# A change to a kernel

A Trainium2 kernel in raw Bass. Each change is traced through the code before it is run; then its result is given, and at the end why.

## The inputs

From the reference program:

~~~python
D_MODEL = 1024
BATCH = 1
SEQ = 256
DEPTH = 2
N_A = DEPTH // 2
N_B = DEPTH - N_A
CONV_W = 3
N_HEADS = 8
HEAD_DIM = D_MODEL // N_HEADS
BLOCK = 256
TOPK = 3
Q_CHUNK = 32
ROT_DIM = HEAD_DIM // 4
ROPE_THETA = 500000.0
MEM_LEN = 256
MEM_HEADS = 4
MEM_HEAD_DIM = D_MODEL // MEM_HEADS
D_FF = ((8 * D_MODEL + 3 * 256 - 1) // (3 * 256)) * 256
EPS = 1e-6
DEPTH_2 = 1
DN_HEADS = 8
DN_HEAD_DIM = 128
DN_WIDTH = DN_HEADS * DN_HEAD_DIM
CONV_K = 5
CHUNK = 64
MLA_HEADS = 8
Q_LORA = 512
KV_LORA = 256
NOPE_DIM = 128
ROPE_DIM = 64
V_DIM = 128
QK_DIM = NOPE_DIM + ROPE_DIM
MLA_WIDTH = MLA_HEADS * V_DIM
ROPE_THETA_2 = 10000.0
Q_BLOCK = 128
N_EXPERTS = 16
CAPACITY_FACTOR = 2
D_EXPERT = 1024
N_BRANCHES = 2
N_MOD = 6
IN_SPLITS = (3 * DN_WIDTH,
             DN_WIDTH,
             2 * DN_HEADS,
             2 * DN_HEADS,
             Q_LORA,
             KV_LORA,
             ROPE_DIM,
             N_BRANCHES * D_MODEL)
N_IN = sum(IN_SPLITS)
def setup_inputs(seed=0):
    out = dict(first_inputs(seed))
    for name, value in second_inputs(seed + 1).items():
        if name != "x":
            out[name + "_2"] = value
    return out
def setup_inputs(seed=0):
    import zlib
    import numpy as np
    out = dict(_drawn_inputs(seed))
    spreads = {}
    factors = {'norm_mem': 8.0,
     'norm_memkv': 8.0,
     'norm_ffn': 3.278,
     'norm_final': 2.714,
     'kv_norm': 8.0,
     'b_mod_2': 4.165,
     'g_mix_2': 5.612,
     'a_log_2': 2.745,
     'dn_o_gain_2': 8.0,
     'q_gain_2': 8.0,
     'w_uq_2': 3.131,
     'kv_gain_2': 8.0,
     'g_ffn_2': 5.005}
    for name, (base, spread) in spreads.items():
        noise = np.random.default_rng([zlib.crc32(name.encode()), seed]).standard_normal(out[name].shape)
        drawn = base * np.exp(spread * noise) if base else spread * noise
        out[name] = __import__('jax').numpy.asarray(drawn.astype(out[name].dtype))
    for name, factor in factors.items():
        out[name] = (out[name] * factor).astype(out[name].dtype)
    return out
~~~

## The kernel

This version passes the check below. Parts that the changes do not touch are left out, as marked.

~~~python
import math
import concourse.bass as bass
import numpy as np
from concourse import mybir
ALU = mybir.AluOpType
ACT = mybir.ActivationFunctionType
F32 = mybir.dt.float32
F32R = mybir.dt.float32r
I32 = mybir.dt.int32
AX_X = mybir.AxisListType.X
P = 128
EPS = 1e-6
# ... lines 13 to 18 left out
D = 1024
KT = D // P
# ... lines 21 to 42 left out
    def do(self, fn, *after):
        self.n += 1
        def run(e):
            for sem, value in after:
                e.wait_ge(sem, value)
            fn(e).then_inc(self.sem, 1)
        self.ops.append(run)
        return (self.sem, self.n)
# ... lines 51 to 59 left out
    def link_but_one(self, ins, last=False):
# ... lines 61 to 64 left out
def build(nc, A, out):
    sbuf_at = {}
    top = [0]
    def place(name, shape, dt, offset=None):
        size = 4 * int(np.prod(shape[1:]))
        if offset is None:
            offset = top[0]
            top[0] += (size + 31) // 32 * 32
        sbuf_at[name] = offset
        return nc.alloc_sbuf_tensor_at(name, list(shape), dt, offset=BASE + offset)
    BASE = (nc.sbuf_base + 63) // 64 * 64
    S = {n: nc.alloc_semaphore(n) for n in (
        "pe_done", "act_done", "dve_done", "pool_done", "sp_done",
        "pe_chain", "act_chain", "dve_chain", "pool_chain",
        "hi_ready", "lo_ready", "chunk_used", "act_evac", "dve_evac")}
# ... lines 80 to 85 left out
    bank = [nc.alloc_psum_tensor(f"bank{b}", [P, BANK], F32) for b in range(8)]
    G = bank[:4]
    X = bank[4:]
# ... lines 89 to 96 left out
    ident = place("ident", [P, P], F32)
    ones = place("ones", [P, P], F32)
    vcol = place("vcol", [P, 256], F32)
    small = place("small", [P, 192], F32)
# ... lines 101 to 109 left out
    F0 = top[0]
# ... lines 111 to 115 left out
        bank = 0
# ... lines 117 to 153 left out
        (dst, src), = parts
# ... lines 155 to 190 left out
    def gemm(n, source, pe_chunk, act_chunk=None, dve_chunk=None, ready=(), act_ready=(),
# ... lines 192 to 199 left out
        st.bank = (b0 + n) % RING
# ... lines 201 to 230 left out
        def runner(split, chunk, waits, sem, evbase, links, chain):
            def run(e):
                def one(c, u):
                    splits(e, c, u, split)
                    if chunk is not None:
                        if isinstance(c, int) and c == 0:
                            for s_, v_ in waits:
                                e.wait_ge(s_, v_)
# ... lines 239 to 242 left out
                if chunk is not None and n >= 2 * RING:
                    for s_, v_ in waits:
                        e.wait_ge(s_, v_)
# ... lines 246 to 290 left out
                        wait_tile(e, k)
                    xs = slice(t * P, (t + 1) * P)
                    w0, w1 = whi[slot][:, k * width:(k + 1) * width], wlo[slot][:, k * width:(k + 1) * width]
                    e.matmul(dst, bh[:, k, xs], w0, start=(k == 0), stop=False)
                    e.matmul(dst, bh[:, k, xs], w1, start=False, stop=False)
                    ins = e.matmul(dst, bl[:, k, xs], w0, start=False, stop=(k == kts - 1))
            return ins
        return chunk
    def copy_fm(dst):
        flat = dst.rearrange("p k t -> p (k t)")
        return lambda e, c, u, ch: e.activation(flat[:, bass.ds(c * BANK, BANK)], G[u][:, :], ACT.Copy)
    def copy_tm(dst, width=256, first=0):
        return lambda e, c, u, ch: e.activation(
            dst[:, :, bass.ds(first + c * width, width)],
            G[u][:, 0:TT * width].rearrange("p (t n) -> p t n", t=TT), ACT.Copy)
    def add_tm(dst, width=256):
        def chunk(e, c, u, ch):
            d = dst[:, :, bass.ds(c * width, width)]
            return e.tensor_tensor(d, d, G[u][:, :].rearrange("p (t n) -> p t n", t=TT), ALU.add)
        return chunk
    VROWS = [("norm_mix", 16), ("norm_mem", 16), ("norm_memkv", 16), ("norm_ffn", 16),
             ("kv_norm", 8), ("conv_w", 24), ("g_mix_2", 8), ("g_ffn_2", 8), ("q_gain_2", 4),
             ("kv_gain_2", 2), ("dn_o_gain_2", 1), ("c_2", 8)]
    vat, r = {}, 0
    for n_, k_ in VROWS:
        vat[n_] = r
# ... lines 317 to 322 stand in the diff
    x_in = nc.alloc_semaphore("x_in")
    pos_in = nc.alloc_semaphore("positions_in")
    pos_i = place("pos_i", [ROPE_2, 2, SEQ], I32, offset=sbuf_at["a_hi"])
    pos_f = place("pos_f", [ROPE_2, 2, SEQ], F32, offset=sbuf_at["a_hi"] + 2048)
    ang = place("ang", [ROPE_2, 8, SEQ], F32, offset=sbuf_at["a_hi"] + 4096)
    def load_x(e):
        e.dma_start(x[:, :, :], A["x"][0].rearrange("(t p) d -> p t d", p=P)).then_inc(x_in, 16)
    act.raw(load_x)
    def load_vectors(e):
        for n_, k_ in VROWS:
            src = A[n_]
            flat = src.rearrange(" ".join("abc"[:len(src.shape)]) + " -> (" + " ".join("abc"[:len(src.shape)]) + ")")
            e.dma_start(vrow[vat[n_]:vat[n_] + k_, 0, :], flat.rearrange("(k p) -> k p", p=P)).then_inc(misc, 16)
# ... lines 336 to 346 stand in the diff
    t_eps = pool.do(lambda e: e.memset(eps[:, 0:1], 128 * EPS), t)
    pool.do(lambda e: e.memset(ident[:, :], 0.0))
    pool.do(lambda e: e.memset(swap1[:, :], 0.0))
    t = pool.do(lambda e: e.memset(swap2[:, :], 0.0))
    t_id = pool.do(lambda e: e.affine_select(out=ident[:, :], in_=ident[:, :], compare_op=ALU.not_equal,
                                             fill=1.0, base=0, pattern=[[-1, P]], channel_multiplier=1), t)
    for sw, n_ in ((swap1, ROT), (swap2, ROPE_2)):
        t = pool.do(lambda e, sw=sw, n_=n_: e.affine_select(
            out=sw[:, :], in_=sw[:, :], compare_op=ALU.not_equal, fill=-1.0, base=-(n_ // 2),
            pattern=[[-1, n_]], channel_multiplier=1), t)
        t = pool.do(lambda e, sw=sw, n_=n_: e.affine_select(
            out=sw[:, :], in_=sw[:, :], compare_op=ALU.not_equal, fill=1.0, base=n_ // 2,
            pattern=[[-1, n_]], channel_multiplier=1), t)
    t_swap = t
    act.raw(lambda e: e.wait_ge(*t_nh))
    for n_ in range(4):
        act.raw(lambda e, n_=n_: e.activation(small[:, 160 + n_:161 + n_], neg_half[:, 0:1], ACT.Copy).then_inc(S["act_evac"], 1))
        act.raw(lambda e, n_=n_: e.activation(small[:, 164 + n_:165 + n_], neg_half[:, 0:1], ACT.Copy).then_inc(S["chunk_used"], 1))
        dve.raw(lambda e, n_=n_: e.memset(small[:, 168 + n_:169 + n_], 0.0).then_inc(S["dve_evac"], 1))
        dve.raw(lambda e, n_=n_: e.memset(small[:, 172 + n_:173 + n_], 0.0).then_inc(S["lo_ready"], 1))
    xfree = {0: None, 1: None, 2: None, 3: None}
    def w5col(w, k):
        return vcol[:, 128 + w * 24 + k:129 + w * 24 + k]
    slot_of = {"n": 0}
    def rstd_rows(src, ready, width, half=None, by_act=False):
        s0 = (slot_of["n"] % 8) * 8
        slot_of["n"] += 1
        ss, rs = small[:, s0:s0 + 2], small[:, s0 + 2:s0 + 4]
        a_ = dve.do(lambda e: e.tensor_tensor_reduce(
            out=xn[:, 0, 0:width], in0=src[:, 0, :], in1=src[:, 0, :], scale=1.0, scalar=0.0,
# ... lines 377 to 380 left out
        if by_act:
            yy = small[:, s0 + 4:s0 + 6]
# ... lines 383 to 390 left out
    def norm_rows(src, ready, half=None, by_act=False):
        rs, t = rstd_rows(src, ready, D, half, by_act)
        t0 = dve.do(lambda e: e.tensor_scalar(xn[:, 0, :], src[:, 0, :], rs[:, 0:1], None, ALU.mult), t)
        t1 = act.do(lambda e: e.activation(xn[:, 1, :], src[:, 1, :], ACT.Copy, scale=rs[:, 1:2]), t)
        return [t0, t1]
    def turn_rows(src, ready):
        toks = []
        for j in range(KT // 2):
            w = list(ready) + [t_id] + ([xfree[j]] if xfree[j] else [])
            for kk in range(2):
                for t_ in range(TT):
                    k = 2 * j + kk
                    tp = pe.do(lambda e, j=j, kk=kk, k=k, t_=t_: e.transpose(
                        X[j][:, kk * SEQ + t_ * P:kk * SEQ + (t_ + 1) * P],
                        src[:, t_, k * P:(k + 1) * P], ident[:, :]), *w)
# ... lines 406 to 408 left out
    def split_features(toks, gain, bias, free, also=(), into=None, behind=None, whole=None):
        tls = []
        to_hi, to_lo = into or (h_hi, h_lo)
        for j in range(KT // 2):
            tp = toks[j]
            if bias is None:
                pair = [(2 * j + kk, X[j][:, kk * SEQ:(kk + 1) * SEQ]) for kk in range(2)]
                for k, xj in pair:
                    th = act.do(lambda e, k=k, xj=xj: e.activation(to_hi[:, k, :], xj, ACT.Copy, scale=gain(k)),
# ... lines 418 to 427 left out
            for kk in range(2):
                k = 2 * j + kk
                if j % 2:
                    te = act.do(lambda e, j=j, kk=kk, k=k, xt=xt: e.activation(
                        xt[:, kk, :], X[j][:, kk * SEQ:(kk + 1) * SEQ], ACT.Identity, bias=bias(k), scale=gain(k)), tp, *also, *war)
                else:
                    te = dve.do(lambda e, j=j, kk=kk, k=k, xt=xt: e.tensor_scalar(
                        xt[:, kk, :], X[j][:, kk * SEQ:(kk + 1) * SEQ], gain(k), bias(k), ALU.mult, ALU.add), tp, *also, *war)
# ... lines 436 to 442 left out
    def norm_to_features(src, ready, gain, bias, free, vector=None, whole=None):
# ... lines 444 to 447 left out
        return split_features(turn_rows(xn, rows), gain, bias, free, whole=whole)
    def attention(heads, kts, scale, score, v, pbuf, ptbuf, ready, causal=None, free=(), vector=None, beside=None):
# ... lines 450 to 459 left out
        def softmax(h, ts):
            b = h % 2
            o = sc0 + b * 16
            mx, nb, den, rd = (small[:, o + 2 * q:o + 2 * q + 2] for q in range(4))
# ... lines 464 to 474 left out
            t = dve.do(lambda e: e.tensor_scalar(nb, mx, -scale, None, ALU.mult), t)
            for t_ in range(TT):
                te = act.do(lambda e, t_=t_: e.activation(
                    p3[:, t_, :], src[:, t_, :], ACT.Exp, bias=nb[:, t_:t_ + 1], scale=scale,
# ... lines 479 to 485 left out
        def turn(h, tp):
            b = h % 2
            w = [tp] + ([xfree[2]] if xfree[2] else []) + [t_id]
            for m in range(2):
                for t_ in range(TT):
                    tok = pe.do(lambda e, m=m, t_=t_, b=b: e.transpose(
                        X[2][:, m * SEQ + t_ * P:m * SEQ + (t_ + 1) * P],
                        pbuf[b][:, t_, m * P:(m + 1) * P], ident[:, :]), *w)
# ... lines 494 to 519 left out
        tp = softmax(0, ts)
# ... lines 521 to 529 left out
                beside[h]()
            tl = values(h, tc)
            tls += [tl] * kts
        tiles_of[tl] = tls
        xfree[0] = xfree[1] = t_soft[heads - 1]
        return tl
    xn_rope = place("xn_rope", [P, KT, SEQ], F32, offset=sbuf_at["xn"])
    qT = place("qT", [P, KT, SEQ], F32, offset=F0)
    kT = place("kT", [P, KT, SEQ], F32, offset=F0 + 8192)
    vv = place("vv", [P, TT, D], F32, offset=F0 + 16384)
    mem = place("mem", [P, TT, D], F32, offset=F0 + 24640)
    pb0 = place("pb0", [P, TT, SEQ], F32, offset=F0 + 32832)
    pb1 = place("pb1", [P, TT, SEQ], F32, offset=F0 + 34880)
    ptb = place("ptb", [P, 2, SEQ], F32, offset=F0 + 38976)
    ht_f = place("ht_f", [P, 2, 2, SEQ], F32, offset=F0 + 38976)
    bc_flat = place("bc_flat", [P, 2 * KT * SEQ], F32, offset=F0)
    bT = bc_flat[:, 0:KT * SEQ].rearrange("p (k t) -> p k t", k=KT)
    cT = bc_flat[:, KT * SEQ:2 * KT * SEQ].rearrange("p (k t) -> p k t", k=KT)
    PADZ = SEQ + CONV1 - 1
    zT = place("zT", [P, KT, PADZ], F32, offset=F0 + 16384)
    causal = place("causal", [P, TT, SEQ], F32, offset=F0 + 36928)
    silu_g = place("silu_g", [P, 2, SEQ], F32, offset=F0)
    prod_g = place("prod_g", [P, 2, SEQ], F32, offset=F0 + 2048)
    KEEP = F0 + 43072
    MW = D // 4
    cw = place("cw", [P, KT, 64], F32, offset=F0 + 41024)
# ... lines 556 to 561 stand in the diff
    MOD_ORDER = (1, 2, 3, 0, 4, 5)
    def mod_load(v_, j):
        n_ = MOD_ORDER.index(v_)
        def load(e):
            if n_:
                e.wait_ge(mod_used, 4 * (n_ - 1) + j + 1)
            e.dma_start(side[j][:, :, :], A["w_mod_2"][0].rearrange("(k p) n -> p k n", p=P)
                        [:, 2 * j:2 * j + 2, v_ * D:(v_ + 1) * D]).then_inc(side_in[j], 16)
        return load
    def modulate(v_, j):
        n_ = MOD_ORDER.index(v_)
        free = list(bank_free[3]) + [t_cw] if j == 0 else []
        def run_pe(e):
            for w in free:
                e.wait_ge(*w)
            e.wait_ge(side_in[j], 16 * (n_ + 1))
            for kk in range(2):
                for c in range(4):
                    ins = e.matmul(G[3][32 * c:32 * c + 32, 0:MW], cw[:, 2 * j + kk, 32 - v_:64 - v_],
                                   side[j][:, kk, c * MW:(c + 1) * MW], start=(j == 0 and kk == 0), stop=(j == 3 and kk == 1))
            ins.then_inc(mod_used, 1)
        pe.raw(run_pe)
        if j == 3:
            done = (mod_used, 4 * n_ + 4)
            if n_ == 0:
                t = dve.do(lambda e: e.tensor_copy(mrow[:, :], G[3][:, 0:MW]), done)
            else:
                t = dve.do(lambda e: e.tensor_tensor(mrow[:, :], mrow[:, :], G[3][:, 0:MW], ALU.add), done, t_mod["row"])
            bank_free[3] = [t]
            t_mod["row"] = t
    t_mod = {}
    mem_in = nc.alloc_semaphore("mem_in")
    def load_mem(e):
        e.dma_start(mem[:, :, :], A["mem"][0].rearrange("(t p) d -> p t d", p=P)).then_inc(mem_in, 16)
    act.raw(load_mem)
    t = pool.do(lambda e: e.memset(causal[:, :, :], 0.0))
    for t_ in range(TT):
        t = pool.do(lambda e, t_=t_: e.affine_select(
            out=causal[:, t_, :], in_=causal[:, t_, :], compare_op=ALU.is_ge, fill=-1e30,
            base=t_ * P, pattern=[[-1, SEQ]], channel_multiplier=1), t)
    t_causal = t
    turned = turn_rows(xn, norm_rows(x, [(x_in, 16)]))
# ... lines 604 to 612 stand in the diff
    t_cw = dve.do(lambda e: e.tensor_copy(cw[:, :, 32:33], csil[:, :].rearrange("p (k a) -> p k a", a=1)), t, t_cw0)
    t = t_swap
    for j in range(2):
        tp_ = pool.do(lambda e, j=j: e.tensor_copy(pos_f[:, j, :], pos_i[:, j, :]), (pos_in, 48))
        t = pool.do(lambda e, j=j: e.tensor_scalar(ang[:, 0, :], pos_f[:, j, :], invf[:, j:j + 1], None, ALU.mult), tp_, t)
        for q, shift in ((0, 0.25), (1, 0.0)):
            t = pool.do(lambda e, s_=shift: e.tensor_scalar(ang[:, 1, :], ang[:, 0, :], 1.0 / TWO_PI, s_, ALU.mult, ALU.add), t)
            t = pool.do(lambda e: e.tensor_scalar(ang[:, 2, :], ang[:, 1, :], ROUND, None, ALU.add), t)
            t = pool.do(lambda e: e.tensor_scalar(ang[:, 1, :], ang[:, 2, :], -ROUND, None, ALU.add), t)
            for part, (a_, b_) in zip((TP1, TP2, TP3), ((0, 2), (2, 3), (3, 2))):
                t = pool.do(lambda e, p_=part, b_=b_: e.tensor_scalar(ang[:, b_, :], ang[:, 1, :], -p_, None, ALU.mult), t)
                t = pool.do(lambda e, a_=a_, b_=b_: e.tensor_tensor(ang[:, b_, :], ang[:, b_, :], ang[:, a_, :], ALU.add), t)
            t = pool.do(lambda e, s_=shift: e.tensor_scalar(ang[:, 3, :], ang[:, 2, :], s_ * TWO_PI, 3.1415925, ALU.add, ALU.min), t)
            t = pool.do(lambda e, j=j, q=q: e.tensor_scalar(ang[:, 4 + 2 * j + q, :], ang[:, 3, :], -3.1415925, None, ALU.max), t)
    t_ang = t
    t_z0 = pool.do(lambda e: e.memset(zT[:, :, 0:CONV1 - 1], 0.0))
    W = A["conv_w_in"][0]
    def copy_bc(first):
        return lambda e, c, u, ch: e.activation(bc_flat[:, (first + c) * BANK:(first + c + 1) * BANK], G[u][:, :], ACT.Copy)
    gemm(4, cols(W), fm_chunk(h_hi, h_lo), act_chunk=copy_bc(0), ready=[th])
    mem_rows = norm_rows(mem, [(mem_in, 16), th], by_act=True)
    gemm(4, cols(W, first=D), fm_chunk(h_hi, h_lo), act_chunk=copy_bc(4))
    t_bc = act_evacs()
    for j, (tab, n_) in enumerate(((rope1, ROT), (rope2, ROPE_2))):
        for q in range(2):
            t_rope = act.do(lambda e, j=j, q=q, tab=tab, n_=n_: e.activation(tab[:, q, :], ang[0:n_, 4 + 2 * j + q, :], ACT.Sin), t_ang)
# ... lines 639 to 665 left out
    gemm(4, cols(A["mem_w_kv"][0]), fm_chunk(*h2), act_chunk=copy_fm(kT), ready=[t_memkv], act_ready=[t_conv_out],
         beside={j: mod_load(1, j) for j in range(4)})
    gemm(4, cols(A["conv_w_out"][0]), tm_chunk(a_hi, a_lo), dve_chunk=add_tm(x), ready=[t_conv_out])
    def mem_attention(l, features, into, key, vector):
        W = A["mem_w_kv"][l]
# ... lines 671 to 677 left out
        gemm(4, cols(A["mem_w_q"][l]), fm_chunk(*into), act_chunk=copy_fm(qT), ready=[tx], act_ready=[tx])
# ... lines 679 to 684 left out
        gemm(4, cols(A["mem_w_o"][l]), tm_chunk(a_hi, a_lo), dve_chunk=add_tm(x), ready=[to])
        for j in range(4):
            sp.raw(mod_load((2, 5)[l], j))
    def ffn(l, prepare=None, between=None):
        tx = norm_to_features(x, [dve_evacs()], lambda k: col("norm_ffn", 8 * l + k), None, [all_used()], vector=(2, 5)[l])
        prepared = prepare() if prepare else None
        W = A["ffn_w_gu"][l].rearrange("(k p) (h n) -> p k h n", p=P, h=2)
# ... lines 692 to 708 left out
        Wd = A["ffn_w_down"][l].rearrange("(c k p) n -> p c k n", p=P, k=2)
# ... lines 710 to 725 left out
    def down(n, source, beside):
# ... lines 727 to 754 left out
        done = {b: (down_bank, 3 * (n0 // 4) + i + 1) for i, b in enumerate(DOWN_BANKS[:3])}
# ... lines 756 to 800 left out
    gemm(4, cols(A["w_kv"]), fm_chunk(h_hi, h_lo), act_chunk=copy_fm(kT), ready=[th], act_ready=[th2])
    t1 = rope_fm(kT, KT, rope1, swap1, ROT, [act_evacs(), th2], xn_rope)
    rows = norm_rows(mem, [(mem_in, 16), t1])
    gemm(4, cols(A["w_kv"], first=D), tm_chunk(h_hi, h_lo), act_chunk=copy_tm(vv))
    t_memkv = split_features(turn_rows(xn, rows), lambda k: col("norm_memkv", 8 + k), None, [all_used()])
    gemm(4, cols(A["moba_w_q"][0]), fm_chunk(*h2), act_chunk=copy_fm(qT), ready=[th2], act_ready=[t_memkv],
# ... lines 807 to 809 left out
    gemm(4, cols(A["mem_w_kv"][1]), fm_chunk(h_hi, h_lo), act_chunk=lambda e, c, u, ch: e.activation(
# ... lines 811 to 815 left out
    gemm(4, cols(A["moba_w_o"][0]), tm_chunk(a_hi, a_lo), dve_chunk=add_tm(x), ready=[to])
# ... lines 817 to 820 left out
    gt = place("gt", [P, 2, D], F32, offset=F0)
    gtb = place("gtb", [P, 2, D], F32, offset=F0 + 24576)
    gfin = place("gfin", [P, D], F32, offset=F0 + 36928)
    mcol = place("mcol", [P, 4, KT], F32, offset=KEEP)
    dtb = place("dtb", [P, 2, 16], F32, offset=KEEP + 128)
    mexp = place("mexp", [P, D], F32, offset=F0 + 8192)
    sel = place("sel", [P, 2, P], F32, offset=F0 + 12288)
    srow = place("srow", [P, 32], F32, offset=F0 + 13312)
    gt_in, gfin_in = nc.alloc_semaphore("gt_in"), nc.alloc_semaphore("gfin_in")
    def load_late(e):
        for w in mem_done:
            e.wait_ge(*w)
        for j, v_ in enumerate((2, 5)):
            e.dma_start(gtb[:, j, :], A["b_mod_2"][:, v_ * D:(v_ + 1) * D].broadcast_to((P, D))).then_inc(gt_in, 16)
        e.dma_start(gfin[:, :], A["norm_final"].rearrange("(a d) -> a d", a=1).broadcast_to((P, D))).then_inc(gfin_in, 16)
        for j, nm in enumerate(("a_log_2", "dt_bias_2")):
            e.dma_start(dtb[:, j, :], A[nm].rearrange("a b c -> a (b c)").broadcast_to((P, 16))).then_inc(gfin_in, 16)
    act.raw(load_late)
    def modulation_prepare():
        after = [all_used(), dve_evacs()]
        row = t_mod["row"]
        t0 = dve.do(lambda e: e.memset(mexp[:, :], 0.0), *after)
        for c in range(4):
            cs = slice(32 * c, 32 * c + 32)
            t1 = dve.do(lambda e, c=c, cs=cs: e.tensor_copy(mexp[cs, c * MW:(c + 1) * MW], mrow[cs, :]), t0, row)
        t = dve.do(lambda e: e.tensor_reduce(srow[:, :], ident[:, :].rearrange("p (c v) -> p v c", c=4), AX_X, ALU.add), t_id, *after)
        for j, v_ in enumerate((2, 5)):
            t2 = dve.do(lambda e, j=j, v_=v_: e.tensor_scalar(sel[:, j, :], ones[:, :], srow[:, v_:v_ + 1], None, ALU.mult), t)
        return row, t1, t2
    def modulation_rows(prepared):
# ... lines 851 to 856 stand in the diff
                mcol[:, j, :].rearrange("p (c h) -> p c h", h=2), src,
                bcol[:, 8 * v_:8 * v_ + 8].rearrange("p (c h) -> p c h", h=2), ALU.add), tp)
            if gain:
# ... lines 860 to 865 stand in the diff
            for hf in range(2):
                b = 1 + hf
                hs = slice(hf * BANK, (hf + 1) * BANK)
                tp = pe.do(lambda e, j=j, b=b, hs=hs: e.matmul(X[b][:, :], sel[:, j, :], mexp[:, hs], start=True, stop=True),
                           t1, t2, xfree[b])
                xfree[b] = dve.do(lambda e, j=j, b=b, hs=hs: e.tensor_tensor(
                    gt[:, j, hs], gtb[:, j, hs], X[b][:, :], ALU.add), tp, (gt_in, 32))
        return tcol
    tx, tx1, tcol = ffn(1, modulation_prepare, modulation_rows)
    C_Z, C_B, C_CQ, C_CKV, C_KR, C_G = 3072, 4096, 4128, 4640, 4896, 4960
    rs, t = rstd_rows(x, [tx], D, tx1)
    for t_ in range(TT):
        t_x0 = dve.do(lambda e, t_=t_, rs=rs: e.scalar_tensor_tensor(
            out=x[:, t_, :], in0=x[:, t_, :], scalar=rs[:, t_:t_ + 1], in1=gfin[:, :],
            op0=ALU.mult, op1=ALU.mult), t, (gfin_in, 48))
    turned = turn_rows(xn, norm_rows(x, [t_x0]))
    th = split_features(turned, lambda k: mcol[:, 1, k:k + 1], lambda k: mcol[:, 0, k:k + 1], [all_used()], also=[tcol])
    Win = A["w_in_2"][0]
    S0 = sbuf_at["w_mod0"]
    qn = place("qn", [P, 8, SEQ], F32, offset=F0 + 8192)
    kn = place("kn", [P, 8, SEQ], F32, offset=F0 + 16384)
    vm = place("vm", [P, TT, D], F32, offset=F0 + 24576)
    AU = 14 * SEQ * 4
    lat = place("lat", [P, 6, SEQ], F32, offset=A0 + AU)
    krr = place("krr", [ROPE_2, 1, SEQ], F32, offset=A0 + AU + 6144)
    qr = place("qr", [ROPE_2, 8, SEQ], F32, offset=sbuf_at["a_lo"] + AU)
    ab = place("ab", [P, TT, 32], F32, offset=KEEP + 288)
    merged = place("merged", [P, TT, D], F32, offset=F0 + 8192)
    gat = place("gat", [P, TT, D], F32, offset=F0 + 16384)
# ... lines 895 to 897 left out
    o_all = place("o_all", [P, TT, 8, P], F32, offset=F0 + 16384)
    qfs = [place("qf0", [P, 4, SEQ], F32, offset=S0 + 8256), place("qf1", [P, 4, SEQ], F32, offset=F0 + 28672)]
    kfs = [place("kf0", [P, 4, SEQ], F32, offset=S0 + 12352), place("kf1", [P, 4, SEQ], F32, offset=F0 + 24576)]
    vfs = [place("vf0", [P, 4, SEQ], F32, offset=S0 + 16448), place("vf1", [P, 4, SEQ], F32, offset=F0 + 32832)]
    o_early = [place("o_early0", [P, 2, 4, P], F32, offset=S0 + 16448), place("o_early1", [P, 2, 4, P], F32, offset=F0 + 32832)]
# ... lines 903 to 910 left out
    kt_ = place("kt_", [P, TT, 4, P], F32, offset=F0 + 36928)
    Sst = place("Sst", [P, NS, P], F32, offset=F0 + 36928)
# ... lines 913 to 922 left out
    blk = place("blk", [P, P], F32, offset=KEEP + 1056)
    tri = place("tri", [P, 2, P], F32, offset=sbuf_at["rope1"])
    hal = place("hal", [P, 2, P], F32, offset=F0 + 41024)
    id64 = place("id64", [P, CH], F32, offset=KEEP + 800)
    msk = place("msk", [P, 3, 2, CH], F32, offset=sbuf_at["rope1"] + 1024)
    lev = place("lev", [P, 6, CH], F32, offset=sbuf_at["rope1"] + 2560)
    gb = place("gb", [P, 8, TT, 16], F32, offset=F0 + 42048)
    glb = place("glb", [P, 2, 32], F32, offset=KEEP + 544)
# ... lines 931 to 989 left out
        dst = slot[:, 0:KT * 96].rearrange("p (k n) -> p k n", k=KT)
# ... lines 991 to 997 left out
        for t_ in range(TT):
# ... lines 999 to 1011 left out
    for j, (k0, k1) in enumerate(((0, 4), (4, 6))):
# ... lines 1013 to 1049 left out
    gemm(4, cols(A["w_uq_2"][0], width=384), uq_chunk, act_chunk=uq_evac, ready=[t_l], act_ready=[t_l], width=4 * 384)
# ... lines 1051 to 1061 left out
        for t_ in range(TT):
# ... lines 1063 to 1076 left out
    gemm(4, cols(A["w_ukv_2"][0], width=512), ukv_chunk, act_chunk=ukv_evac, width=2 * BANK)
# ... lines 1078 to 1090 left out
    for b in range(2):
        cs = slice(64 * b, 64 * b + 64)
        pool.do(lambda e, b=b, cs=cs: e.memset(blk[cs, cs], 1.0), t)
        pool.do(lambda e, b=b, cs=cs: e.memset(hal[cs, b, :], 1.0), t)
        t2 = pool.do(lambda e, b=b, cs=cs: e.memset(tri[cs, :, cs], 1.0), t)
        pool.do(lambda e, cs=cs: e.affine_select(out=id64[cs, :], in_=id64[cs, :], compare_op=ALU.not_equal,
                                                 fill=1.0, base=0, pattern=[[-1, CH]], channel_multiplier=1), t2)
        pool.do(lambda e, cs=cs: e.affine_select(out=tri[cs, 0, cs], in_=tri[cs, 0, cs], compare_op=ALU.is_ge,
                                                 fill=0.0, base=0, pattern=[[1, CH]], channel_multiplier=-1), t2)
        pool.do(lambda e, cs=cs: e.affine_select(out=tri[cs, 1, cs], in_=tri[cs, 1, cs], compare_op=ALU.is_ge,
                                                 fill=0.0, base=0, pattern=[[-1, CH]], channel_multiplier=1), t2)
# ... lines 1102 to 1106 left out
        for l in range(6):
            sz = 2 ** (l + 1)
            v_ = lev[cs, l, :].rearrange("p (n s) -> p n s", s=sz)
            t3 = pool.do(lambda e, v_=v_, sz=sz: e.affine_select(
                out=v_, in_=v_, compare_op=ALU.is_ge, fill=0.0, base=0,
                pattern=[[-sz, CH // sz], [0, sz]], channel_multiplier=1), t2)
            t3 = pool.do(lambda e, v_=v_, sz=sz: e.affine_select(
                out=v_, in_=v_, compare_op=ALU.is_ge, fill=0.0, base=sz - 1,
# ... lines 1115 to 1133 left out
    t1 = act.do(lambda e: e.activation(s2, s2, ACT.Ln, bias=1.0), t1)
# ... lines 1135 to 1137 left out
    def sig_tm(dst, func, first=0):
# ... lines 1139 to 1143 left out
    for t_ in range(TT):
# ... lines 1145 to 1150 left out
        tp = pe.do(lambda e, b=b: e.matmul(X[0][:, 64 + 32 * b:96 + 32 * b], hal[:, b, :], ggf, start=True, stop=True))
# ... lines 1152 to 1163 left out
    for kind, g_ in enumerate((be, eg)):
# ... lines 1165 to 1169 left out
    def streams(v_, h0):
        return v_.rearrange("p t (d h) -> p t d h", d=2)[:, :, :, h0:h0 + 4]
    def f4(buf, t_):
        return buf[:, t_, :, :]
    def as4(v_):
        return v_.rearrange("p (d h) j -> p d h j", d=2)
# ... lines 1176 to 1179 left out
    class Group:
# ... lines 1181 to 1184 left out
        def setup(self, banks, bfree, *free):
# ... lines 1186 to 1193 left out
            for j in range(4):
                tp = pe.do(lambda e, j=j: e.matmul(B[j][:, :], ones[:, :], sq2[:, 2 * j:2 * j + 2, :].rearrange("p k t -> p (k t)"),
                                                   start=True, stop=True), squares[j], *bfree[j])
                td = act.do(lambda e, j=j: e.activation(sq2[:, 2 * j:2 * j + 2, :].rearrange("p k t -> p (k t)"), B[j][:, :],
                                                        ACT.Ln, scale=(128.0 if j < 2 else 1.0),
                                                        bias=eps[:, 0:1] if j < 2 else eps[:, 1:2]), tp, t_eps)
# ... lines 1200 to 1202 left out
            for j in range(4):
                src = (qf, kf)[j // 2][:, (j % 2) * 2:(j % 2) * 2 + 2, :]
                td = act.do(lambda e, j=j: e.activation(sq2[:, 2 * j:2 * j + 2, :], sq2[:, 2 * j:2 * j + 2, :], ACT.Exp, scale=-0.5), lengths[j])
# ... lines 1206 to 1210 left out
            for n_, (g_, buf) in enumerate(((gc, bsc), (beta, bsc2))):
# ... lines 1212 to 1217 left out
            for n_, buf in enumerate((bsc, bsc2)):
# ... lines 1219 to 1234 left out
            for n_, other in enumerate((kf, qf)):
# ... lines 1236 to 1278 left out
        def inverse(self, *free):
            TT_, T_ready = self.TT, self.T_ready
            def turn_heads(src, dst, *after):
                for t_ in range(TT):
# ... lines 1283 to 1285 left out
                    for h in range(4):
                        tp = pe.do(lambda e, b=b, h=h, t_=t_: e.transpose(
                            G[b][:, h * P:(h + 1) * P], src[:, h, t_ * P:(t_ + 1) * P], ident[:, :]), *w)
# ... lines 1289 to 1358 left out
        def recur(self, *free):
            h0, qf, kf, TT_, IT = self.h0, self.qf, self.kf, self.TT, self.IT
            early = o_early[self.grp]
            bc4 = lambda v_, n=P: v_.rearrange("p (h a) -> p h a", a=1).broadcast_to((n, 4, P))
# ... lines 1363 to 1455 left out
    def mla_out(c):
# ... lines 1457 to 1459 left out
        gemm(1, cols(A["w_o_mla_2"][0], first=c * 256), tm_chunk(a_hi, a_lo), dve_chunk=chunk,
# ... lines 1461 to 1490 left out
    def ga_chunks():
# ... lines 1492 to 1495 left out
        act.do(lambda e: e.activation(small[:, 176:177], eps[:, 0:1], ACT.Sqrt), t_eps)
# ... lines 1497 to 1502 left out
    class OutNorm:
# ... lines 1504 to 1534 left out
        def features(self, j, bk, *free):
            for kk in range(2):
                for t_ in range(TT):
                    tp = pe.do(lambda e, kk=kk, t_=t_: e.transpose(
                        bk[:, kk * SEQ + t_ * P:kk * SEQ + (t_ + 1) * P],
                        self.o[:, t_, 2 * j + kk, :], ident[:, :]), self.ts[j], *free)
# ... lines 1541 to 1545 left out
            th = act.do(lambda e: e.activation(hi, x3, ACT.Copy, scale=gain), tp)
# ... lines 1547 to 1618 left out
    def turn_columns(src, c, bk, *w):
        for kk in range(2):
            for t_ in range(TT):
                tp = pe.do(lambda e, kk=kk, t_=t_: e.transpose(
                    bk[:, kk * SEQ + t_ * P:kk * SEQ + (t_ + 1) * P],
                    src[:, t_, (2 * c + kk) * P:(2 * c + kk + 1) * P], ident[:, :]), *w)
# ... lines 1625 to 1628 left out
        tp = turn_columns(merged, c, X[c], t_in, xfree[c])
# ... lines 1630 to 1636 left out
    for c in range(4):
        gemm(1, cols(A["w_o_dn_2"][0], first=c * 256), dn_chunk(c), dve_chunk=merge(c), dve_links=1,
             dve_ready=[t_gates_z, onorm[1].ts[1]])
        t_merge[c] = dve_evacs()
        if c:
            merged_features(c - 1, t_merge[c - 1])
    merged_features(3, t_merge[3])
    t_merged = t_merge[3]
    tiles_of[feats[-1]] = feats
    E, C = N_EXP, CAP
    NSLOT = 18
    first = st.n + 4
    ring_at = [sbuf_at[f"{n_}{(first + i) % RING}"] for i in range(RING) for n_ in ("w_raw", "w_hi")]
    wexp = [place(f"w_exp{i}", [P, 2, D], F32, offset=at)
            for i, at in enumerate((F0 + 24576, F0 + 32768, A0 + 16384, A0 + 24576, A0 + 32768, S0, S0 + 24576,
                                    S0 + 8192, S0 + 16384, *ring_at, XN))]
    e_in = [nc.alloc_semaphore(f"expert_in{s_}") for s_ in range(NSLOT)]
    def order():
        for x_ in range(E):
            for j in range(4):
                yield "w_gate_2", x_, j
            for j in range(4):
                yield "w_up_2", x_, j
            if x_:
                for j in range(4):
                    yield "w_down_2", x_ - 1, j
        for j in range(4):
            yield "w_down_2", E - 1, j
# ... lines 1665 to 1671 stand in the diff
    rw_in = nc.alloc_semaphore("router_in")
    def early_experts(e):
        for w in t_o:
            e.wait_ge(*w)
        e.dma_start(rw[:, :, :], A["w_router_2"][0].rearrange("(k p) n -> p k n", p=P)).then_inc(rw_in, 16)
        for n_ in range(6):
            load_expert(e, n_)
        e.wait_ge(*t_gated)
        load_expert(e, 6)
    sp.raw(early_experts)
    cE, m8, sm, iot = small[:, 64:80], small[0:E, 80:88], small[:, 88:96].rearrange("p (a t) -> p a t", a=4), small[:, 96:128]
    by_k = lambda v_: mcol[:, v_, :].rearrange("p (k a) -> p k a", a=1).broadcast_to((P, KT, E))
    xr = place("xr", [P, KT, SEQ], F32, offset=A0)
    jx = place("jx", [P, TT, D], F32, offset=A0 + 8192)
    cur = place("cur", [E, 2, SEQ], F32, offset=A0 + 40960)
    mk_ = place("mk_", [E, SEQ], F32, offset=A0 + 43008)
    zr = place("zr", [E, SEQ], F32, offset=A0 + 44032)
    t_z0r = pool.do(lambda e: e.memset(zr[:, :], 0.0), *t_o, pool_last())
    t_i = pool.do(lambda e: e.iota(iot, pattern=[[1, C]], base=1, channel_multiplier=0,
                                   allow_small_or_imprecise_dtypes=True), t_z0r)
    t = pool.do(lambda e: e.tensor_tensor(rwg[:, :, :], rw[:, :, :], by_k(2), ALU.mult), (rw_in, 16), *t_o, t_i)
    t_b = dve.do(lambda e: e.tensor_reduce(aff[:, 0, 0, :], rwg[:, :, :].rearrange("p k n -> p n k"), AX_X, ALU.add), t)
    t_rw = pool.do(lambda e: e.tensor_tensor(rwg[:, :, :], rw[:, :, :], by_k(3), ALU.mult), t_b)
    tp = pe.do(lambda e: e.matmul(X[0][:, 0:E], ones[:, :], aff[:, 0, 0, :], start=True, stop=True), t_b, xfree[0])
    t_cE = dve.do(lambda e: e.tensor_copy(cE, X[0][:, 0:E]), tp)
    xfree[0] = t_cE
    act.do(lambda e: e.activation(small[:, 177:178], neg_half[:, 0:1], ACT.Exp))
# ... lines 1699 to 1708 left out
    ssq = small[:, 128:136].rearrange("p (t c) -> p t c", t=TT)
    t_sq, t_xr, t_log = [], {}, None
    def row_squares(c, t_in):
        for t_ in range(TT):
# ... lines 1713 to 1716 left out
            else:
                t_sq.append(dve.do(lambda e, t_=t_: e.tensor_tensor_reduce(
                    out=jx[:, t_, cs], in0=x[:, t_, cs], in1=x[:, t_, cs], scale=1.0, scalar=0.0,
# ... lines 1720 to 1722 left out
        tp = turn_columns(x, c, X[b], t_in, xfree[b])
# ... lines 1724 to 1726 left out
        for t_ in range(TT):
# ... lines 1728 to 1732 left out
    for c in range(4):
        gemm(1, cols(A["w_out_2"][0], first=c * 256), tm_chunk(h_hi, h_lo), dve_chunk=residual(c), dve_links=1,
# ... lines 1735 to 1745 left out
    rs, rq = small[:, 136:138], small[:, 138:140]
# ... lines 1747 to 1749 left out
    xeT = place("xeT", [P, KT, E * C], F32, offset=F0 + 8192)
    ye = place("ye", [P, E // 4, D], F32, offset=sbuf_at["h_hi"])
    Sa = place("Sa", [P, TT, E * C], F32R, offset=A0)
# ... lines 1753 to 1755 left out
    hx = [place(f"hx{j}", [P, KT * C], F32, offset=A0 + 14336 + 1024 * j) for j in range(2)]
    hT = [place(f"hT{j}", [P, 2, P], F32, offset=F0 + 41024 + 1024 * j) for j in range(2)]
    cap_free = [all_used(), t_x1]
    x_hi, x_lo = (buf[:, :, :].rearrange("p k t -> p (k t)").rearrange("p (t d) -> p t d", t=TT) for buf in (h_hi, h_lo))
    def rows_hi(t_):
        act.do(lambda e: e.activation(x_hi[:, t_, :], x[:, t_, :], ACT.Copy, scale=rs[:, t_:t_ + 1]), t_rs, all_used())
    def rows_lo(t_):
        tn = act.do(lambda e: e.activation(xn[:, t_, :], x[:, t_, :], ACT.Copy, scale=rs[:, t_:t_ + 1]), t_rs)
# ... lines 1764 to 1767 left out
    col3 = lambda v_: v_.rearrange("p (t a) -> p t a", a=1).broadcast_to((P, TT, E))
    a0, a1 = aff[:, 0, :, :], aff[:, 1, :, :]
    for t_ in range(TT):
# ... lines 1771 to 1782 left out
    for t_ in range(TT):
        tp = pe.do(lambda e, t_=t_: e.transpose(X[1][0:E, t_ * P:(t_ + 1) * P], a0[:, t_, :], ident[:, :]), t_aff, xfree[1])
    t = dve.do(lambda e: e.tensor_copy(cur[:, 0, :], X[1][0:E, 0:SEQ]), tp, *cap_free)
    xfree[1] = t
    for r_ in range(C // 8):
        a_, b_ = r_ % 2, (r_ + 1) % 2
        t = dve.do(lambda e, a_=a_: e.max(m8, cur[:, a_, :]), t)
        t = dve.do(lambda e, a_=a_, b_=b_: e.match_replace(cur[:, b_, :], m8, cur[:, a_, :], -1.0), t)
    ps = cur[:, 1, :]
    t = dve.do(lambda e: e.tensor_scalar(mk_[:, :], cur[:, 0, :], 0.0, None, ALU.is_lt), t)
    t = dve.do(lambda e: e.tensor_tensor_scan(ps, mk_[:, :], zr[:, :], 0.0, ALU.add, ALU.add), t, t_z0r)
    t = dve.do(lambda e: e.tensor_tensor(ps, ps, mk_[:, :], ALU.mult), t)
    for t_ in range(TT):
        tp = pe.do(lambda e, t_=t_: e.transpose(X[0][:, t_ * E:(t_ + 1) * E], ps[:, t_ * P:(t_ + 1) * P], ident[0:E, 0:E]), t, xfree[0])
    t = dve.do(lambda e: e.tensor_copy(a1, X[0][:, 0:TT * E].rearrange("p (t n) -> p t n", t=TT)), tp)
    xfree[0] = t
    e4 = lambda buf, t_: buf[:, t_, :].rearrange("p (e c) -> p e c", e=E)
    t_S = {}
    for t_ in range(TT):
        t_S[t_] = dve.do(lambda e, t_=t_: e.tensor_tensor(
            e4(Sa, t_), iot.rearrange("p (a c) -> p a c", a=1).broadcast_to((P, E, C)),
            a1[:, t_, :].rearrange("p (e a) -> p e a", a=1).broadcast_to((P, E, C)), ALU.is_equal), t, t_i, *cap_free)
    for t_ in range(TT):
        t_SG = dve.do(lambda e, t_=t_: e.tensor_tensor(
            e4(SG, t_), e4(Sa, t_).bitcast(F32), a0[:, t_, :].rearrange("p (e a) -> p e a", a=1).broadcast_to((P, E, C)), ALU.mult), t_S[t_])
    xe_at = {}
    for k in range(KT):
# ... lines 1810 to 1819 stand in the diff
    NCH = 12 * E
    e_used, e_silu, e_hid, e_turned, e_hT, e_yea, e_yev, e_gates, e_out = (nc.alloc_semaphore(n_) for n_ in (
        "expert_chunk_used", "expert_silu", "expert_hidden", "expert_turned", "expert_hidden_T",
        "expert_y_act", "expert_y_dve", "gates_turned", "expert_group_out"))
    XG, XD, XT = X[0:2], X[2], X[3]
    chunk_at = {key: n_ for n_, key in enumerate(order())}
    def used(name, x_, j):
        return (e_used, chunk_at[name, x_, j] + 1)
    def sp_experts(e):
        for n_ in range(7, NCH):
            if n_ == 7:
                e.wait_ge(*t_merged)
            elif 9 <= n_ < 17:
                e.wait_ge(S["chunk_used"], RING + first - 4 + (n_ - 9) // 2 + 1)
            elif n_ == 17:
                e.wait_ge(*t_rows[1])
            elif n_ >= NSLOT:
                e.wait_ge(e_used, n_ - NSLOT + 1)
            load_expert(e, n_)
    sp.raw(sp_experts)
    W4 = D // 4
    def pe_experts(e):
        e.wait_ge(*t_SG)
        def chunk(name, x_, j, dst, lhs):
            n_ = chunk_at[name, x_, j]
            if n_ < 4:
                e.wait_ge(*xe_at[2 * j + 1])
            e.wait_ge(e_in[n_ % NSLOT], 16 * (n_ // NSLOT + 1))
            for kk in range(2):
                for c in range(4):
                    ins = e.matmul(dst[32 * c:32 * c + 32, :], lhs(2 * j + kk),
                                   wexp[n_ % NSLOT][:, kk, c * W4:(c + 1) * W4],
                                   start=(j == 0 and kk == 0), stop=(j == 3 and kk == 1))
            ins.then_inc(e_used, 1)
        def gate_up(x_):
            if x_ >= 2:
                e.wait_ge(e_hid, x_ - 1)
            for name, o_ in (("w_gate_2", 0), ("w_up_2", W4)):
                for j in range(4):
                    chunk(name, x_, j, XG[x_ % 2][:, o_:o_ + W4], lambda k: xeT[:, k, x_ * C:(x_ + 1) * C])
        def down(x_):
            e.wait_ge(e_hT, x_ + 1)
            if x_:
                e.wait_ge(e_yea, x_)
                e.wait_ge(e_yev, x_)
            else:
                e.wait_ge(e_gates, 2)
            for j in range(4):
                chunk("w_down_2", x_, j, XD[:, 0:W4], lambda k: hT[x_ % 2][:, k % 2, (k // 2) * C:(k // 2 + 1) * C])
        def turn_hidden(x_):
            e.wait_ge(e_hid, x_ + 1)
            if x_:
                e.wait_ge(e_hT, x_)
# ... lines 1873 to 1879 stand in the diff
                for t_ in range(TT):
                    o_ = (g_ % 2) * SEQ + t_ * P
                    ins = e.transpose((XD, XT)[g_ // 2][:, o_:o_ + P], SG[:, t_, g_ * P:(g_ + 1) * P], ident[:, :])
            ins.then_inc(e_gates, 1)
        def group_out(g_):
            e.wait_ge(e_yea, 4 * g_ + 4)
            e.wait_ge(e_yev, 4 * g_ + 4)
            for t_ in range(TT):
                for hf in range(2):
                    e.matmul(G[2 * t_ + hf][:, :], GT[:, g_, t_ * P:(t_ + 1) * P], ye[:, g_, hf * BANK:(hf + 1) * BANK],
                             start=(g_ == 0), stop=(g_ == E // 4 - 1)).then_inc(e_out, 1)
        for x_ in range(E):
            gate_up(x_)
            if x_ == 0:
                turn_gates()
            else:
                down(x_ - 1)
            turn_hidden(x_)
            if x_ % 4 == 1 and x_ > 4:
                group_out(x_ // 4 - 1)
        down(E - 1)
        group_out(E // 4 - 1)
    pe.raw(pe_experts)
    gf2 = place("gf2b", [P, D], F32, offset=A0)
    g2_in = nc.alloc_semaphore("g_final_in")
    def load_g2(e):
        for w in done_before:
            e.wait_ge(*w)
        e.dma_start(gf2[:, :], A["g_final_2"].rearrange("(a d) -> a d", a=1).broadcast_to((P, D))).then_inc(g2_in, 16)
    act.raw(load_g2)
    def act_experts(e):
# ... lines 1911 to 1917 left out
        def hidden_T(x_):
# ... lines 1919 to 1921 left out
            e.activation(hT[x_ % 2][:, :, :], XT[:, 0:W4].rearrange("p (c q) -> p c q", c=2), ACT.Copy).then_inc(e_hT, 1)
# ... lines 1923 to 1928 left out
        for x_ in range(E):
            silu(x_)
            if x_ == 0:
                e.wait_ge(e_gates, 1)
                for b in range(2):
                    ins = e.activation(GT[:, 2 * b:2 * b + 2, :], (XD, XT)[b][:, :].rearrange("p (g t) -> p g t", g=2), ACT.Copy)
# ... lines 1935 to 1940 left out
    def dve_experts(e):
        for w in done_before:
            e.wait_ge(*w)
        def hidden(x_):
# ... lines 1945 to 1947 left out
            e.tensor_tensor(hx[x_ % 2][:, :], sg[x_ % 2][:, :], XG[x_ % 2][:, W4:2 * W4], ALU.mult).then_inc(e_hid, 1)
# ... lines 1949 to 1954 left out
        for x_ in range(E):
# ... lines 1956 to 1961 left out
    for t_ in range(TT):
# ... lines 1963 to 1968 left out
    for t_ in range(TT):
        dve.do(lambda e, t_=t_, rs=rs: e.scalar_tensor_tensor(
            out=x[:, t_, :], in0=x[:, t_, :], scalar=rs[:, t_:t_ + 1], in1=gf2[:, :],
            op0=ALU.mult, op1=ALU.mult), t, (g2_in, 16))
# ... lines 1973 to 1980 left out
def kernel(**inputs):
# ... lines 1982 to 1984 left out
    arrays, A = {}, {}
    for name, value in list(inputs.items()) + list(constants().items()):
        a = np.ascontiguousarray(value)
        arrays[f"in_{name}_dram"] = a
        A[name] = nc.dram_tensor(f"in_{name}_dram", a.shape, mybir.dt.from_np(a.dtype), kind="ExternalInput").ap()
    out = nc.dram_tensor("out_0_dram", [1, SEQ, D], F32, kind="ExternalOutput").ap()
    build(nc, A, out)
    r = run_bass_kernel_spmd(nc, [arrays], core_ids=[0])
    return r.results[0]["out_0_dram"]
~~~

## The check

Each version is built for the chip and then run in the instruction-level simulator with its race detector on. The run must end, and the outputs must be finite and agree with the reference within bounds. A version can fail by a data race, a semaphore race, a deadlock, NaN or inf, wrong values, a read of memory that it has not written, or a refusal by the build. The simulator fills memory that was never written with NaN and refuses most reads of bytes that still belong to an earlier tile.

## Change 1, to the kernel above

~~~diff
--- before.py
+++ after.py
@@ -317,6 +317,7 @@
         r += k_
     V1 = r
     vrow = place("vrow", [P, 3, P], F32, offset=F0)
+    vpair = place("vpair", [12, 256], F32, offset=F0 + 1536)
     def col(name, k=0):
         return vcol[:, vat[name] + k:vat[name] + k + 1]
     misc = nc.alloc_semaphore("vectors_in")
@@ -336,11 +337,13 @@
         w5 = A["conv_w_2"][0].rearrange("w (k p) -> (w k) p", p=P)
         e.dma_start(vrow[0:CONV2 * 24, 1, :], w5).then_inc(misc, 16)
         e.dma_start(vrow[0:48, 2, :], A["b_mod_2"].rearrange("a (k p) -> (a k) p", p=P)).then_inc(misc, 16)
+        for j, v_ in enumerate((A["b_mod_2"][:, 3 * D:4 * D], A["b_mod_2"][:, 4 * D:5 * D], A["g_ffn_2"])):
+            e.dma_start(vpair[4 * j:4 * j + 4, :], v_.rearrange("a (c n) -> (a c) n", c=4)).then_inc(misc, 16)
         e.dma_start(invf[:, :], A["inv_freq"]).then_inc(pos_in, 16)
         for j, nm in enumerate(("positions", "positions_2")):
             e.dma_start(pos_i[:, j, :], A[nm].broadcast_to((ROPE_2, SEQ))).then_inc(pos_in, 16)
     act.raw(load_vectors)
-    MISC = (misc, 16 * (len(VROWS) + 2))
+    MISC = (misc, 16 * (len(VROWS) + 5))
     t_ones = pool.do(lambda e: e.memset(ones[:, :], 1.0))
     t_nh = pool.do(lambda e: e.memset(neg_half[:, :], -0.5))
     t = pool.do(lambda e: e.memset(eps[:, :], EPS))
@@ -556,6 +559,8 @@
     csil = place("csil", [P, KT], F32, offset=KEEP + 256)
     mrow = place("mrow", [P, MW], F32, offset=KEEP + 288)
     bcol = place("bcol", [P, 48], F32, offset=KEEP + 1312)
+    bpair = place("bpair", [P, 16], F32, offset=KEEP + 1504)
+    xgain, xbias = small[:, 140:148], small[:, 148:156]
     mod_used = nc.alloc_semaphore("mod_used")
     side_in = [nc.alloc_semaphore(f"mod_in{s}") for s in range(RING)]
     t_cw0 = pool.do(lambda e: e.memset(cw[:, :, :], 0.0))
@@ -604,9 +609,15 @@
     first_splits()
     pe.do(lambda e: e.transpose(G[3][:, 0:V1], vrow[0:V1, 0, :], ident[0:V1, 0:V1]), MISC, t_id)
     pe.do(lambda e: e.transpose(G[3][:, 128:128 + 120], vrow[0:120, 1, :], ident[0:120, 0:120]))
-    t = pe.do(lambda e: e.transpose(G[3][:, 248:296], vrow[0:48, 2, :], ident[0:48, 0:48]))
+    pe.do(lambda e: e.transpose(G[3][:, 248:296], vrow[0:48, 2, :], ident[0:48, 0:48]))
+    pairs = vpair[:, :].rearrange("r (p h) -> r h p", h=2)
+    for h in range(2):
+        t = pe.do(lambda e, h=h: e.transpose(G[3][:, 296 + 12 * h:308 + 12 * h], pairs[:, h, :], ident[0:12, 0:12]))
     dve.do(lambda e: e.tensor_copy(vcol[:, 0:V1], G[3][:, 0:V1]), t)
     dve.do(lambda e: e.tensor_copy(bcol[:, :], G[3][:, 248:296]))
+    by_pair = G[3][:, 296:320].rearrange("p (h j c) -> p j c h", h=2, j=3)
+    for j, dst in enumerate((bpair[:, 0:8], bpair[:, 8:16], xgain)):
+        dve.do(lambda e, j=j, dst=dst: e.tensor_copy(dst.rearrange("p (c h) -> p c h", h=2), by_pair[:, j, :, :]))
     t_vcol = dve.do(lambda e: e.tensor_copy(vcol[:, 128:248], G[3][:, 128:248]))
     th = split_features(turned, lambda k: col("norm_mix", k), None, [t_vcol])
     t = act.do(lambda e: e.activation(csil[:, :], vcol[:, vat["c_2"]:vat["c_2"] + KT], ACT.Silu), t_vcol)
@@ -851,6 +862,9 @@
         row, t1, t2 = prepared
         for h in range(2):
             tp = pe.do(lambda e, h=h: e.transpose(X[0][:, h * P:(h + 1) * P], mrow[:, h * P:(h + 1) * P], ident[:, :]), row, xfree[0])
+        for h in range(2):
+            tp = pe.do(lambda e, h=h: e.transpose(X[0][:, (2 + h) * P:(3 + h) * P], mrow[:, :].rearrange("p (q h) -> p h q", h=2)[:, h, :],
+                                                  ident[:, :]))
         for j, (v_, gain) in enumerate(((0, None), (1, "g_mix_2"), (3, None), (4, "g_ffn_2"))):
             src = X[0][:, 0:2 * P].rearrange("p (h c v) -> p c h v", h=2, c=4)[:, :, :, v_]
             t = dve.do(lambda e, j=j, v_=v_, src=src: e.tensor_tensor(
@@ -860,6 +874,11 @@
                 t = dve.do(lambda e, j=j, gain=gain: e.scalar_tensor_tensor(
                     out=mcol[:, j, :], in0=mcol[:, j, :], scalar=1.0, in1=vcol[:, vat[gain]:vat[gain] + KT],
                     op0=ALU.add, op1=ALU.mult), t)
+        pv = X[0][:, 2 * P:4 * P].rearrange("p (h c v) -> p v c h", h=2, c=4)
+        ch2 = lambda v_: v_.rearrange("p (c h) -> p c h", h=2)
+        t = dve.do(lambda e: e.tensor_tensor(ch2(xbias), pv[:, 4, :, :], ch2(bpair[:, 8:16]), ALU.add), tp, t)
+        t = dve.do(lambda e: e.scalar_tensor_tensor(out=xgain, in0=xbias, scalar=1.0, in1=xgain, op0=ALU.add, op1=ALU.mult), t)
+        t = dve.do(lambda e: e.tensor_tensor(ch2(xbias), pv[:, 3, :, :], ch2(bpair[:, 0:8]), ALU.add), t)
         xfree[0] = t
         tcol = t
         for j in range(2):
@@ -1665,7 +1684,7 @@
     def load_expert(e, n_):
         name, x_, j = list(order())[n_]
         e.dma_start(wexp[n_ % NSLOT][:, :, :],
-                    A[name][0][x_].rearrange("(k p) n -> p k n", p=P)[:, 2 * j:2 * j + 2, :]).then_inc(e_in[n_ % NSLOT], 16)
+                    A[name][0][x_][256 * j:256 * j + 256, :].rearrange("(p k) n -> p k n", k=2)).then_inc(e_in[n_ % NSLOT], 16)
     rw = place("rw", [P, KT, N_EXP], F32, offset=KEEP + 128)
     rwg = place("rwg", [P, KT, N_EXP], F32, offset=KEEP + 640)
     aff = place("aff", [P, 2, TT, N_EXP], F32, offset=KEEP + 1152)
@@ -1810,10 +1829,10 @@
         b = k % 4
         for n_, (t_, part) in enumerate((t_, part) for t_ in range(TT) for part in (x_hi, x_lo)):
             tp = pe.do(lambda e, b=b, k=k, t_=t_, part=part, n_=n_: e.matmul(
-                G[b][:, :], part[:, t_, k * P:(k + 1) * P], Sa[:, t_, :],
+                G[b][:, :], part[:, t_, (k // 2) * 256:(k // 2 + 1) * 256].rearrange("p (q h) -> p h q", h=2)[:, k % 2, :], Sa[:, t_, :],
                 start=(n_ == 0), stop=(n_ == 3)), t_S[t_], t_rows[t_], *bank_free[b])
         xe_at[k] = act.do(lambda e, b=b, k=k: e.activation(xeT[:, k, :], G[b][:, :], ACT.Identity,
-                                                           bias=mcol[:, 2, k:k + 1], scale=mcol[:, 3, k:k + 1]), tp, *cap_free)
+                                                           bias=xbias[:, k:k + 1], scale=xgain[:, k:k + 1]), tp, *cap_free)
         bank_free[b] = [xe_at[k]]
     done_before = [(S["pe_done"], pe.n), (S["act_done"], act.n), (S["dve_done"], dve.n), act_evacs(), dve_evacs()]
     act.do(lambda e: e.activation(small[:, 178:179], neg_half[:, 0:1], ACT.Silu))
@@ -1873,7 +1892,7 @@
             else:
                 e.wait_ge(e_gates, 2)
             for c in range(2):
-                ins = e.transpose(XT[:, c * P:(c + 1) * P], hx[x_ % 2][:, c * P:(c + 1) * P], ident[:, :])
+                ins = e.transpose(XT[:, c * P:(c + 1) * P], hx[x_ % 2][:, :].rearrange("p (q h) -> p h q", h=2)[:, c, :], ident[:, :])
             ins.then_inc(e_turned, 1)
         def turn_gates():
             for g_ in range(E // 4):
~~~

### Trace

1. The diff, hunk by hunk.
 - `vpair` [12,256] at F0+1536.
 - Three DMAs into `vpair` on the Activation queue, each +16 on `misc`; `MISC` becomes `len(VROWS) + 5`.
 - `bpair` [P,16] at KEEP+1504; `xgain`, `xbias` are `small` columns 140:148 and 148:156.
 - Two more transposes into `G[3]` columns 296..319, and three DVE copies out.
 - `modulation_rows`: two more transposes into `X[0]` columns 256..511, then three DVE ops.
 - `load_expert`: row order inside a 256-row block becomes (p k).
 - The xe matmul's stationary operand has step 2; the evacuation uses `xbias`/`xgain`.
 - The `turn_hidden` transpose reads `hx` with step 2.

2. Placement of `vpair`. `vrow` is 3*128*4 = 1536 bytes, so it ends exactly at F0+1536. `vpair` covers F0+1536..2560. Which writer reaches these bytes first? `bc_flat` at F0: `copy_bc(0)` writes F0+0..2048 at c=0 and F0+2048..4096 at c=1. That evacuation follows the gemm matmuls, whose `ready=[th]` follows `t_vcol`, which follows DVE's wait on the last `vpair` transpose. The other early tensors printed are `mem` (F0+24640), `causal` (F0+36928), `cw` (F0+41024) and `zT` (F0+16384), all clear of it.

3. The `misc` count. `VROWS` has 12 entries; 12 + w5 + b_mod = 14, plus 3 = 17, and `len(VROWS) + 5` is 17. The wait therefore needs every increment in full: 272. The Trainium skill's DMA page says only the full count means all data landed, and this waits on exactly the total, so no partial fill can satisfy it.

4. Shapes of the DMAs. `b_mod_2[:, 3*D:4*D]` is [1,1024] and splits to c=4, n=256, giving [4,256] into rows 4j..4j+4. The merge `(a c)` joins a size-1 dim whose stride is 6144; whether the builder minds is not printed, but one element has no stride to honour. `g_ffn_2` must be rank 2. It takes 8 rows of 128, so 1024 values, and a per-layer parameter at DEPTH_2 = 1 fits [1,1024]; its declaration is left out. A small build risk remains here.

5. Transposes into `G[3]`. `pairs[:, h, :]` is 12 partitions by 128 elements with step 2; the output is [128,12] at 296+12h, so 296..307 and 308..319, below 512. Columns 248..295 before it hold the b_mod rows. Do the new transposes wait for data? The first transpose of the group waits `MISC` and `t_id` on the PE queue, and these follow it on that queue. Each is a single overwrite, and clearing has_written bits leaves the neighbours' data alone, as the PSUM page says.

6. DVE copies out of `G[3]`. The first copy waits `t`, now the last transpose; matmuls complete in program order on PE per the TensorE page, so all earlier outputs have landed. `by_pair` decodes column 12h + 4j + c as (h j c), matching row 4j+c. The copy to k = 2c+h holds v[256c + 2p + h]. `dst` (c h) is [P,4,2] and the source is [P,4,2]. The three copies stand before `t_vcol`; the DVE queue is strict FIFO, and gemm's use of bank 3 comes after `th`, hence after `t_vcol`. `modulate` waits `t_cw`, later still. No bank collision follows.

7. `bpair` bytes. `bcol` is KEEP+1312 plus 192 = 1504; `bpair` runs 1504..1568. Later `blk` [P,P] at KEEP+1056 runs to 1568, so the space exists, and `blk` overlaps `bcol` and `bpair` alike. Is `blk` written before `bpair` is read? `bpair` is last read by the third new DVE op, and `tcol = t` is that op; `th` of the second block waits `also=[tcol]`. The wait on `blk`'s first write is in left-out lines, though it is placed well after this block. `aff` ends at KEEP+1408 and `rwg` at 1152.

8. `small` columns 140..155. Printed users: rstd slots 0..63, `cE` 64:80, `m8` 80:88, `sm` 88:96, `iot` 96:128, `ssq` 128:136, `rs`/`rq` 136:140, warm-up writes 160..175, then 176..178. None falls in 140..155. `sc0` in attention and the statistics of `OutNorm` are left out, so a hidden use cannot be excluded; `xgain` must survive from the first vectors to the experts.

9. `modulation_rows`. `mrow[32c+v, n]` holds modulation v at 256c+n, because `cw` column 32 read through `32 - v_` lands on row v. The new transposes put `mrow[:, 2q+h]` at columns (2+h)*128+32c+v, for q = 0..127. `pv` splits 256 columns as (h=2, c=4, v=32), so `pv[:, 4, :, :]` is [p,c,h] = mod4[256c+2p+h]. Bank room: 512 columns exactly. The first transpose waits `xfree[0]`, and the new pair follows on the queue; `tp` is the last, so the DVE reads follow all four.

10. The three DVE ops. `xbias = mod4 + bpair[8:16]` (scale, loaded as j=1); `xgain = (xbias + 1) * xgain` with g_ffn_2 (j=2); `xbias = mod3 + bpair[0:8]`. Each waits the token before it, so the DVE page's read-after-write warning is met. Each has at most one PSUM input. `xfree[0] = t` then covers the last read of `X[0]`. The write of `xgain` long before is covered through `row`, a later DVE token that PE waited on before `tp`.

11. Expert gate and up. Chunk j, kk multiplies `wexp[p, kk]` = row 256j+2p+kk by `xeT[:, 2j+kk]`. For k=5: stationary columns 512..767, step 2, offset 1, so feature 512+2q+1; the weight at j=2, kk=1 is row 512+2p+1. They agree, as do k=0 (2q) and k=7 (768+2q+1). `xbias[:, 5]` is c=2, h=1: 512+2p+1. The step runs along the partition and the operand stays SBUF, 128 columns. The Trainium skill gives no rule against a stepped stationary fp32r operand.

12. Expert down. `hx[32c+s, n]` is hidden c*256+n. The transpose with h=c_ reads n=2q+h, so `hT[q, h, 32c+s]` is hidden 256c+2q+h. `lhs(k)` takes k%2 and block k//2; the weight is row 256j+2p+kk. At k=0, 3 and 7 this gives 2q, 256+2q+1 and 768+2q+1, equal on both sides. Output columns are unchanged, so `ye` and `group_out` hold.

13. Does any reader still expect the old order? The router uses `rw` in (k p) with `by_k(2)` and `by_k(3)` of `mcol`, whose rows 2 and 3 are still computed. `turn_columns` for the logits is untouched. `w_mod_2` loads use their own path. The `e_in` counts are unchanged: one DMA, +16.

14. Ordering of the `xbias` readers. The activation waits `tp`, which waits `t_S` on DVE, issued long after `tcol`, so the write precedes the read.

15. Weighing. The permutation is applied consistently to weights, activations, gains and hidden units. What remains is unseen: another user of `small` 140..155, or of KEEP+1504 between the write of `bpair` and its last read, and the rank of `g_ffn_2`. The riskiest new access is the late read of `xgain` in `small`, ordered by `tp` and `t` in its own op. The forecast is a pass.

Verdict before the run: it passes the check (chance of passing: 84 in 100).

### Result

The version passed the check. It also gave the right result on a Trainium2 chip.

## Why change 1 passed

A near version failed with a data race:

~~~text
PsumBankConflict: PSUM bank conflict (core 0): DVE READ(bank4) and the earlier PE WRITE(bank4) both use PSUM bank 4, partitions 0-31, and nothing orders them: the earlier instruction is PE instruction #5945 and engine DVE is only synchronized with PE instructions through #5943.
Prior Instruction I-5747 :  PE Matmult out=[dt.float32@bank4_set+384:[[512, 128], [1, 128]]] in=[dt.float32@ident_69_set:[[128, 128], [1, 128]], dt.float32@mrow_103_set+1:[[256, 128], [2, 128]]] start_tensor_calc=True stop_tensor_calc=True is_transpose=True tile_size=(128, 128) tile_position=(0, 0)  update:S[pe_done]++1
[cut]
~~~

From that version to this one:

~~~diff
--- before.py
+++ after.py
@@ -863,4 +863,7 @@
         for h in range(2):
             tp = pe.do(lambda e, h=h: e.transpose(X[0][:, h * P:(h + 1) * P], mrow[:, h * P:(h + 1) * P], ident[:, :]), row, xfree[0])
+        for h in range(2):
+            tp = pe.do(lambda e, h=h: e.transpose(X[0][:, (2 + h) * P:(3 + h) * P], mrow[:, :].rearrange("p (q h) -> p h q", h=2)[:, h, :],
+                                                  ident[:, :]))
         for j, (v_, gain) in enumerate(((0, None), (1, "g_mix_2"), (3, None), (4, "g_ffn_2"))):
             src = X[0][:, 0:2 * P].rearrange("p (h c v) -> p c h v", h=2, c=4)[:, :, :, v_]
@@ -872,7 +875,4 @@
                     out=mcol[:, j, :], in0=mcol[:, j, :], scalar=1.0, in1=vcol[:, vat[gain]:vat[gain] + KT],
                     op0=ALU.add, op1=ALU.mult), t)
-        for h in range(2):
-            tp = pe.do(lambda e, h=h: e.transpose(X[0][:, (2 + h) * P:(3 + h) * P], mrow[:, :].rearrange("p (q h) -> p h q", h=2)[:, h, :],
-                                                  ident[:, :]))
         pv = X[0][:, 2 * P:4 * P].rearrange("p (h c v) -> p v c h", h=2, c=4)
         ch2 = lambda v_: v_.rearrange("p (c h) -> p c h", h=2)
~~~

The easiest place to break is `X[0]`, which is bank 4. `modulation_rows` now puts four transposes into it, while DVE reads the first two results in the loop `for j, (v_, gain) in enumerate(...)`. The two new transposes carry no wait of their own, so only their position protects them. They stand before the loop and reassign `tp`. Each tensor_tensor reading `src` waits `tp`, so all four PE writes have completed before any DVE read of the bank.

In the near version the same lines stood after the loop. The loop reads then waited only for the second original transpose, and the unwaited new ones could write bank 4 during them. The message fits: DVE is "only synchronized with PE instructions through #5943", and the conflicting write is #5945, at `bank4_set+384` from `mrow_103_set+1`, which is the new transpose with h=1. The printed part of the message shows no DVE instruction; by the diff it is one of the four loop reads, since the first `xbias` op after them waits the new `tp`.

The columns are disjoint (0..255 against 256..511), but that does not help. The deciding rule is the Trainium skill's PSUM page: two engines on the same bank and quadrant at once collide, whatever the address. The message applies it to partitions 0-31. This version passed in the simulator and on the chip; the near version on a chip: not run.

The trace in hindsight. Step 9 decided it: "`tp` is the last, so the DVE reads follow all four". It did not state that a bank is shared even by disjoint columns. Step 15 is false: it says the `xgain` read is "ordered by `tp` and `t` in its own op". That op waits only `t`; `tp` is waited by the `xbias` op before it, as the diff prints. Step 15 also named this read as the riskiest access, while the near version broke at the transposes into `X[0]`. Steps 4, 7 and 8 rested partly on left-out lines: the rank of `g_ffn_2`, the wait before `blk` is written, other users of `small` columns 140 to 155. The pass settles these for this version.

To carry over. When a PE write is added to a PSUM bank that another engine already reads, check that every such read waits for the new write or that the write waits for the reads, even where the columns are disjoint.
